# A change to a kernel

A Trainium2 kernel in raw Bass. Each change is traced through the code before it is run; then its result is given, and at the end why.

## The inputs

From the reference program:

~~~python
D_MODEL = 1024
BATCH = 1
SEQ = 256
DEPTH = 2
N_EVEN = (DEPTH + 1) // 2
N_ODD = DEPTH // 2
NORM_EPS = 1e-6
D_FF = 2816
CONV_WIDTH = D_MODEL // 2
CONV_GROUPS = 8
CONV_TAPS = 3
RWKV_WIDTH = D_MODEL - CONV_WIDTH
RWKV_HEAD = 64
RWKV_HEADS = RWKV_WIDTH // RWKV_HEAD
DECAY_RANK = 32
ICLR_RANK = 32
GATE_RANK = 96
RWKV_GN_EPS = 64e-5
RWKV_SHIFT_COLS = 3 * RWKV_WIDTH + DECAY_RANK + ICLR_RANK + GATE_RANK
EVEN_IN = 3 * CONV_WIDTH + RWKV_SHIFT_COLS
_RWKV_SPLITS = (RWKV_WIDTH, 2 * RWKV_WIDTH, 3 * RWKV_WIDTH,
                3 * RWKV_WIDTH + DECAY_RANK, 3 * RWKV_WIDTH + DECAY_RANK + ICLR_RANK)
MLA_HEADS = 8
Q_RANK = 384
KV_RANK = 256
NOPE_DIM = 128
ROPE_DIM = 64
V_DIM = 128
QK_DIM = NOPE_DIM + ROPE_DIM
ODD_IN = Q_RANK + KV_RANK + ROPE_DIM
ROPE_THETA = 10000.0
Q_BLOCK = 128
ATTN_SCALE = QK_DIM ** -0.5
DEPTH_2 = 1
CHUNK = 64
D_CONV = 512
CONV_WIDTH_2 = 31
N_HEADS = 8
HEAD_DIM = 64
D_ATTN = N_HEADS * HEAD_DIM
D_MIX = D_CONV + D_ATTN
EPS = 1e-6
def setup_inputs(seed=0):
    out = dict(first_inputs(seed))
    for name, value in second_inputs(seed + 1).items():
        if name != "x":
            out[name + "_2"] = value
    return out
def setup_inputs(seed=0):
    import zlib
    import numpy as np
    out = dict(_drawn_inputs(seed))
    spreads = {}
    factors = {'rwkv_w_up': 3.009,
     'rwkv_k_k': 4.663,
     'rwkv_k_a': 7.826,
     'rwkv_ln_w': 8.0,
     'rwkv_ln_b': 5.745,
     'mla_q_a_norm': 8.0,
     'mla_kv_a_norm': 8.0,
     'mla_q_norm': 8.0,
     'mla_k_norm': 8.0,
     'ffn1_norm_2': 3.399,
     'conv_b_2': 3.432,
     'conv_ln_b_2': 7.648,
     'out_norm_conv_2': 12.328,
     'ffn2_norm_2': 4.72,
     'mix_norm_2': 3.93,
     'conv_ln_g_2': 4.027,
     'out_norm_attn_2': 8.0}
    for name, (base, spread) in spreads.items():
        noise = np.random.default_rng([zlib.crc32(name.encode()), seed]).standard_normal(out[name].shape)
        drawn = base * np.exp(spread * noise) if base else spread * noise
        out[name] = __import__('jax').numpy.asarray(drawn.astype(out[name].dtype))
    for name, factor in factors.items():
        out[name] = (out[name] * factor).astype(out[name].dtype)
    return out
~~~

## The kernel

This version passes the check below. Parts that the changes do not touch are left out, as marked.

~~~python
from contextlib import ExitStack
import numpy as np
import concourse.bass as bass
from concourse import mybir
F32 = mybir.dt.float32
F32R = mybir.dt.float32r
I32 = mybir.dt.int32
ALU = mybir.AluOpType
ACT = mybir.ActivationFunctionType
X = mybir.AxisListType.X
P = 128
T = 256
D = 1024
KD = D // P
# ... lines 15 to 26 left out
LOG_W = float(np.exp(-0.5))
# ... lines 28 to 42 left out
    def done(self, instruction, name):
        self.finished += 1
        assert self.value[name] == self.finished, (name, self.value[name], self.finished)
        instruction.then_inc(self.sem, 1)
LEVELS = (2, 4, 8, 16, 32)
CONST_COLS = {}
# ... lines 49 to 84 left out
PARAM_COLS = {}
# ... lines 86 to 123 left out
def blocks(w, cols=P):
# ... lines 125 to 129 left out
def weight_units(a):
# ... lines 131 to 141 left out
    def ffn(gate, up, down):
# ... lines 143 to 199 left out
def build(nc, units_gu, units_dn, x_in, positions, constants, params, low_rank, final_gain, out, stages=STAGES):
    first_pair, n_units = [], 0
# ... lines 202 to 205 left out
    with ExitStack() as ctx:
# ... lines 207 to 215 left out
        h_hi, h_lo = sb("h_hi", [P, KD, T], F32R), sb("h_lo", [P, KD, T], F32R)
        silu = sb("silu", [P, 2, T])
# ... lines 218 to 232 left out
        banks = ctx.enter_context(nc.psum_tensor("banks", [P, 8, 512], F32))
        def const(name, n=P):
            return cst[0:n, CONST_COLS[name]]
        def pcol(name, i=0, n=P, at=0):
            c = PARAM_COLS[name].start + i
            return par[at:at + n, c:c + 1]
# ... lines 239 to 263 left out
        def landed(eng, sems, pair, p):
            eng.wait_ge(sems[p], 16 * (pair + 1))
# ... lines 266 to 268 left out
        def hi_gu(act, pair, p):
            landed(act, gu_landed, pair, p)
            count(act, gu_used, 2 * pair + p - 1)
            nc.scalar.copy(gu_hi[:, p, :], raw_gu[:, p, :]).then_inc(gu_hi_ready, 1)
        def hi_dn(act, pair, p, n=DN):
# ... lines 274 to 276 left out
        def lo_gu(dve, pair, p):
            dve.wait_ge(gu_hi_ready, 2 * pair + p + 1)
            nc.vector.tensor_tensor(gu_lo[:, p, :], raw_gu[:, p, :], gu_hi[:, p, :].bitcast(F32),
                                    ALU.subtract).then_inc(gu_lo_ready, 1)
        def lo_dn(dve, pair, p, n=DN):
            dve.wait_ge(dn_hi_ready, 2 * pair + p + 1)
            count(dve, dn_lo_ready, 2 * pair + p)
            nc.vector.tensor_tensor(dn_lo[:, p, 0:n], raw_dn[:, p, 0:n], dn_hi[:, p, 0:n].bitcast(F32),
                                    ALU.subtract).then_inc(dn_lo_ready, 1)
        def lo_dn_pool(pool, pair, p, n=DN):
            pool.wait_ge(dn_hi_ready, 2 * pair + p + 1)
            count(pool, dn_lo_ready, 2 * pair + p)
            nc.gpsimd.tensor_tensor(dn_lo[:, p, 0:n], raw_dn[:, p, 0:n], dn_hi[:, p, 0:n].bitcast(F32),
                                    ALU.subtract).then_inc(dn_lo_ready, 1)
# ... lines 291 to 301 left out
        def h_hi_act(act, s):
            for b in range(4):
                act.wait_ge(xT_ready, 4 * s + b + 1)
                for i in range(2):
                    k = 2 * b + i
                    ins = nc.scalar.activation(h_hi[:, k, :], banks[:, first_bank(s) + b, i * T:(i + 1) * T], ACT.Copy,
                                               scale=pcol("norms", s * KD + k))
# ... lines 309 to 313 left out
        def squares_act(act, s, t, loaded=False):
            if t == 0 and not loaded:
                nc.scalar.preload_act_table_set("natural_log_exp_and_others")
            if s == 0:
                act.wait_ge(x_loaded[t], 16)
            else:
                act.wait_ge(x_ready, 4 * s - 2 + 2 * t)
            nc.scalar.activation(xn[:, t, :], x[:, t, :], ACT.Square,
                                 accum_out=sumsq[:, t:t + 1]).then_inc(squares_ready, 1)
        def inverse_root_act(act, s):
# ... lines 324 to 327 left out
            nc.scalar.activation(rstd[:, :], rstd[:, :], ACT.Exp, scale=-0.5).then_inc(rstd_ready, 1)
# ... lines 329 to 364 left out
        def ffn_index(s):
            return sum(k == "ffn" for k in stages[:s])
        def add_to_x(dve, s):
            if s + 1 < len(stages) and stages[s] != "ffn":
                lo_gu(dve, first_pair[s + 1], 0)
            if stages[s] == "ffn":
                dve.wait_ge(half_ready, ffn_index(s) + 1)
            elif stages[s] == "fox":
                wait(dve, FX, "act", "rs_conv")
                wait(dve, FX, "dve", ("attn", 3))
            scale = rstd_half if stages[s] == "ffn" else FST["rs_conv"] if stages[s] == "fox" else None
            for t in range(2):
                for c in range(2):
                    if 2 * t + c < 3:
                        dve.wait_ge(quarters_summed, 3 * s + 2 * t + c + 1)
                    else:
                        dve.wait_ge(gu_used if stages[s] == "even" else dn_used, last_unit[s])
                    nc.vector.scalar_tensor_tensor(
                        out=x[:, t, c * 512:(c + 1) * 512], in0=banks[:, (0 if stages[s] == "mla" else 4) + 2 * t + c, :],
                        scalar=1.0 if scale is None else scale[:, t:t + 1],
                        in1=x[:, t, c * 512:(c + 1) * 512], op0=ALU.mult, op1=ALU.add).then_inc(x_ready, 1)
        def ffn_act(act, pair, p, f, ahead):
            hi_dn(act, pair, p)
            act.wait_ge(gate_ready, f + 1)
            nc.scalar.activation(silu[:, p, :], silu[:, p, :], ACT.Silu).then_inc(silu_ready, 1)
            act.wait_ge(act_ready, f + 1)
            nc.scalar.copy(act_hi[:, p, :], act32[:, p, :]).then_inc(act_hi_ready, 1)
            if ahead:
                hi_gu(act, pair + 1, p)
        def ffn_dve(dve, pair, p, f, ahead):
            dve.wait_ge(gu_used, 2 * pair + p + 1)
            nc.vector.tensor_tensor(silu[:, p, :], banks[:, p, 0:T], rstd_row, ALU.mult).then_inc(gate_ready, 1)
            dve.wait_ge(silu_ready, f + 1)
            nc.vector.tensor_tensor(act32[:, p, :], silu[:, p, :], banks[:, p, T:2 * T],
                                    ALU.mult).then_inc(act_ready, 1)
            dve.wait_ge(act_hi_ready, f + 1)
            nc.vector.tensor_tensor(act_lo[:, p, :], act32[:, p, :], act_hi[:, p, :].bitcast(F32),
                                    ALU.subtract).then_inc(act_lo_ready, 1)
            if ahead:
                lo_gu(dve, pair + 1, p)
        def ffn_up(pe, pair, p, f, norm=None):
            if norm == 0:
                pe.wait_ge(first_gate, 2)
            else:
                pe.wait_ge(gu_lo_ready, 2 * pair + p + 1)
            count(pe, act_ready, f - 1)
            for side in range(2):
                if norm == 0 and side == 1:
                    pe.wait_ge(gu_lo_ready, 1)
                for k in range(KD):
                    if norm is not None and side == 0 and k % 2 == 0:
                        pe.wait_ge(h_lo_ready, 4 * norm + k // 2 + 1)
                    w = slice((side * KD + k) * P, (side * KD + k + 1) * P)
                    ins = three_products(banks[:, p, side * T:(side + 1) * T],
                                         (gu_hi[:, p, w], gu_lo[:, p, w]), (h_hi[:, k, :], h_lo[:, k, :]),
                                         k == 0, k == KD - 1)
            ins.then_inc(gu_used, 1)
        def ffn_down(pe, pair, p, f, first, last):
            pe.wait_ge(dn_lo_ready, 2 * pair + p + 1)
            pe.wait_ge(act_lo_ready, f + 1)
            for t in range(2):
                tok = slice(t * P, (t + 1) * P)
                for c in range(2):
                    w = slice(c * 512, (c + 1) * 512)
# ... lines 429 to 433 left out
        def ffn_number(s):
            return FFN_UNITS * sum(k == "ffn" for k in stages[:s])
        HALF = FFN_UNITS // 2
        def ffn_all_act(act, s):
            b, f = first_pair[s], ffn_number(s)
            if s == 0:
                h_hi_act(act, s)
                landed(act, gu_landed, 0, 0)
                nc.scalar.copy(gu_hi[:, 0, UP_HALF], raw_gu[:, 0, UP_HALF]).then_inc(gu_hi_ready, 1)
                hi_gu(act, 0, 1)
                for t in range(2):
                    squares_act(act, s, t)
# ... lines 446 to 454 stand in the diff
                for p in range(early, 2):
                    hi_gu(act, b, p)
            nc.scalar.preload_act_table(ACT.Silu)
            rstd_row_act(act, s)
            first = 0
# ... lines 460 to 467 left out
            ffn_act(act, b + i, 0, f + 2 * i, s + 1 < len(stages))
            ffn_act(act, b + i, 1, f + 2 * i + 1, False)
        def ffn_all_dve(dve, s):
            b, f = first_pair[s], ffn_number(s)
            if s == 0:
# ... lines 473 to 475 left out
                nc.vector.tensor_tensor(gu_lo[:, 0, GATE_HALF], raw_gu[:, 0, GATE_HALF], gu_hi[:, 0, GATE_HALF].bitcast(F32),
                                        ALU.subtract).then_inc(first_gate, 1)
            h_lo_dve(dve, s)
            if s > 0 and stages[s - 1] in ("ffn", "mla", "fox"):
                lo_gu(dve, b, 1)
                rstd_row_dve(dve, s)
            else:
                if s == 0:
                    dve.wait_ge(gu_hi_ready, 1)
                    nc.vector.tensor_tensor(gu_lo[:, 0, UP_HALF], raw_gu[:, 0, UP_HALF], gu_hi[:, 0, UP_HALF].bitcast(F32),
                                            ALU.subtract).then_inc(gu_lo_ready, 1)
# ... lines 487 to 501 left out
            ffn_dve(dve, b + i, 0, f + 2 * i, s + 1 < len(stages))
            ffn_dve(dve, b + i, 1, f + 2 * i + 1, False)
            add_to_x(dve, s)
        def ffn_all_pool(pool, s):
            b = first_pair[s]
# ... lines 507 to 511 left out
        def ffn_all_pe(pe, s):
            b, f = first_pair[s], ffn_number(s)
# ... lines 514 to 524 left out
        def unit(s, u):
            return first_pair[s] + u // 2, u % 2
        def split_act(act, s, u, n=DN):
            if 2 * first_pair[s] + u + 1 < last_unit[s]:
                hi_gu(act, *unit(s, u + 1))
            hi_dn(act, *unit(s, u), n)
        def split_dve(dve, s, u, n=DN):
            if 2 * first_pair[s] + u + 1 < last_unit[s]:
                lo_gu(dve, *unit(s, u + 1))
            lo_dn(dve, *unit(s, u), n)
        def gu_weights(pe, s, u):
            pair, p = unit(s, u)
            pe.wait_ge(gu_lo_ready, 2 * pair + p + 1)
            return lambda a, n: (gu_hi[:, p, a:a + n], gu_lo[:, p, a:a + n])
        def dn_weights(pe, s, u):
            pair, p = unit(s, u)
            pe.wait_ge(dn_lo_ready, 2 * pair + p + 1)
# ... lines 542 to 546 left out
        def part_used(eng, s, u, part):
            eng.wait_ge((gu_used, dn_used)[part], 2 * first_pair[s] + u + 1)
# ... lines 549 to 557 left out
        D_AT = ((7, 0), (2, 0), (7, 256))
# ... lines 559 to 612 left out
        def rows64(g):
            return slice(64 * g, 64 * g + 64)
# ... lines 615 to 649 left out
        def even_act(act, s):
# ... lines 651 to 654 left out
            def evac(i):
                after(act, "pe", ("tile", i))
                if i < MIXED:
                    m = 96 if i in LOW_TILES else P
                    ins = nc.scalar.activation(tile_target(i), tile_place(i), ACT.Copy,
                                               scale=omu[0:m, mix_column(i):mix_column(i) + 1])
# ... lines 661 to 689 left out
            nc.scalar.activation(rstd[:, 1:2], rstd[:, 1:2], ACT.Exp, scale=-0.5).then_inc(rstd_ready, 1)
# ... lines 691 to 731 left out
            for name, slot, i, sign in (("e0", E0, 1, -1.0), ("em", EM, 0, 1.0), ("e1", E1, 0, -1.0)):
                done(nc.scalar.activation(c4(slot).rearrange("p j (m t) -> p j m t", m=2), sums[:, i], ACT.Exp,
                                          scale=sign * LOG_W), name)
# ... lines 735 to 817 left out
        def even_dve(dve, s):
            done = EV["dve"].done
            tt, ts, stt = nc.vector.tensor_tensor, nc.vector.tensor_scalar, nc.vector.scalar_tensor_tensor
# ... lines 821 to 823 left out
            cols = lambda name, n: par[:, PARAM_COLS[name].start:PARAM_COLS[name].start + n]
# ... lines 825 to 1029 left out
        def even_pe(pe, s):
            done = EV["pe"].done
            mm = nc.tensor.matmul
# ... lines 1033 to 1186 left out
            for n in range(3):
                m, c = divmod(n, 2)
                for j in range(4):
                    for g in range(2):
                        bank, at = D_AT[n]
# ... lines 1192 to 1262 left out
        def wait(eng, S, who, name):
            eng.wait_ge(S[who].sem, S[who].value[name])
# ... lines 1265 to 1338 left out
            def done(ins, name):
                MS["pool"].done(ins, name)
                pool.wait_ge(MS["pool"].sem, MS["pool"].finished)
# ... lines 1342 to 1430 left out
        def mla_act(act, s):
# ... lines 1432 to 1456 left out
            def hi_c(blocks, bank, at, gain):
                for i, j in enumerate(blocks):
                    ins = nc.scalar.activation(h_hi[:, j, :], banks[:, bank, (at + i) * T:(at + i + 1) * T], ACT.Copy,
                                               scale=gain[i])
# ... lines 1461 to 1480 left out
            def value(g, t):
                mla_there(act, s, ("v", g, t))
                done(nc.scalar.activation(v_mla[:, t, g * 512:(g + 1) * 512], banks[:, 6 + t, :], ACT.Copy,
                                          scale=MST["sig_kv"][:, t:t + 1]), ("v", g, t))
# ... lines 1485 to 1493 left out
            def queries(g, t):
                mla_there(act, s, ("q", g, t))
                wait(act, MS, "dve", ("ss_k", g, t))
                for i in range(2):
                    bank = 4 * g + 2 * t + i
# ... lines 1499 to 1510 left out
            def exponentials(g, i):
                wait(act, MS, "dve", ("shift", g, i))
                for hh in (2 * i, 2 * i + 1):
                    for b, cols in enumerate(BLOCKS_Q):
                        ins = nc.scalar.activation(probs[g][:, hh, cols], banks[:, 4 * g + hh, cols], ACT.Exp,
                                                   bias=softmax_cols(g, "shift")[:, hh, b:b + 1],
                                                   scale=of_heads["rs_q"][:, g, b, hh:hh + 1],
# ... lines 1518 to 1575 left out
        def mla_dve(dve, s):
            tt, ts, stt = nc.vector.tensor_tensor, nc.vector.tensor_scalar, nc.vector.scalar_tensor_tensor
# ... lines 1578 to 1703 left out
        def mla_pe(pe, s):
            done = MS["pe"].done
            mm = nc.tensor.matmul
            tokens = lambda t: slice(t * P, (t + 1) * P)
# ... lines 1708 to 1825 left out
            def attend(g):
                for i in range(2):
                    wait(pe, MS, "dve", ("probs", g, i))
                    for hh in (2 * i, 2 * i + 1):
                        for c in range(3):
                            ins = nc.tensor.transpose(banks[:, 4 * g + hh, c * P:(c + 1) * P],
                                                      probs[g][:, hh, c * P:(c + 1) * P], ident)
                    done(ins, ("probsT", g, i))
                for i in range(2):
                    wait(pe, MS, "act", ("probsT", g, i))
                    for hh in (2 * i, 2 * i + 1):
                        h = 4 * g + hh
                        o = banks[:, 4 * g + 2 * i, hh % 2 * T:(hh % 2 + 1) * T]
                        pt = probsT[g][:, hh, :]
                        mm(o, v_mla[:, 0, h * P:(h + 1) * P], pt[:, 0:T], start=True, stop=False)
                        ins = mm(o[:, P:T], v_mla[:, 1, h * P:(h + 1) * P], pt[:, T:3 * P], start=False, stop=True)
# ... lines 1842 to 1864 left out
        MIX["mla"] = {"pe": mla_pe, "act": mla_act, "dve": mla_dve, "pool": mla_pool, "early": mla_early_pool}
# ... lines 1866 to 1875 left out
        u_pad, acc, k_ch, q_ch, sq_o = (by_block(Fx[n]) for n in ("u_pad", "acc", "kT", "qT", "sq"))
# ... lines 1877 to 1882 left out
        fox_mask, select_r = (act_hi[:, :, :].rearrange("p a t -> p (a t)")[:, c] for c in (slice(0, 3 * P), slice(3 * P, 3 * P + 8)))
        fox_ident, c_rows = (act_lo[:, :, :].rearrange("p a t -> p (a t)")[:, c] for c in (slice(0, P), slice(P, 4 * P)))
        at, FST = 0, {}
        for name, n in (("rstd8", 2), ("z", 16), ("low", 16), ("soft", 16), ("bn", 12), ("mv", 4), ("rs_var", 2), ("rs_attn", 2),
# ... lines 1887 to 1894 left out
        def fox_names():
            halves = lambda name, g: [(name, g, 0), (name, g, 1)]
            pe = [("ag", 0), ("uT", 0), "fT", ("kT", 0), ("kT", 1), "cum", "q", ("qT", 0), ("qT", 1)]
            pe += halves("scores", 0) + [("uT", 1)] + halves("scores", 1)
            pe += halves("probsT", 0) + halves("probsT", 1) + [("o", 0), ("o", 1)]
            pe += [("accT", 0), ("accT", 1), "ss_attn", ("yT", 0), ("yT", 1), "attn_rows", "ss_conv"]
            act = ["rstd8", ("sig", 0), ("uT", 0), "diag", "k", "f", "exp_f", "ln_f", ("kT", 0), ("kT", 1), "c_hi", "q", ("qT", 0),
# ... lines 1902 to 1908 stand in the diff
            score = lambda g, i: [("max", g, i), ("shift", g, i)]
            dve = [("u", 0)] + taps(0, 0, A[3]) + ["z", "nabs", "low"] + taps(0, A[3], A[4]) + ["logf"] + taps(0, A[4], A[5])
# ... lines 1911 to 1917 stand in the diff
            return {"pe": pe, "act": act, "dve": dve, "pool": pool}
        FX = stage_steps("fox", fox_names())
        fox_consts, fox_mask_ready = sem("fox_consts"), sem("fox_mask_ready")
        def fox_there(eng, s, name):
            ends = {"k": (2, 0), "f": (2, 1), ("ag", 1): (5, 0), "v": (6, 1)}
# ... lines 1923 to 1933 left out
        def fox_pool(pool, s):
            pool.wait_ge(fox_consts, 16)
            pool.wait_ge(x_ready, 4 * s)
            nc.gpsimd.tensor_copy(select_r, select)
            nc.gpsimd.tensor_copy(fox_ident, ident)
            nc.gpsimd.tensor_scalar(fox_mask, const("causal"), -1.0e30, None, ALU.max).then_inc(fox_mask_ready, 1)
        def fox_act(act, s):
            done = FX["act"].done
            cp = nc.scalar.copy
            hi_gu(act, *unit(s, 1))
            hi_dn(act, *unit(s, 0))
            nc.scalar.preload_act_table_set("natural_log_exp_and_others")
            h_hi_act(act, s)
            for t in range(2):
                squares_act(act, s, t, loaded=True)
            inverse_root_act(act, s)
            act.wait_ge(rstd_ready, rstds_before(s) + 2)
            done(nc.scalar.activation(FST["rstd8"], rstd[:, :], ACT.Copy, scale=FOX_SCALE), "rstd8")
            hi_dn(act, *unit(s, 1))
            hi_gu(act, *unit(s, 2))
            hi_dn(act, *unit(s, 2), 64)
            def sigmoids(i):
                fox_there(act, s, ("ag", i))
                for t in range(2):
                    ins = nc.scalar.activation(sig[:, t, i * T:(i + 1) * T], banks[:, 4 + 2 * i + t, T:2 * T], ACT.Sigmoid,
                                               scale=rstd[:, t:t + 1])
# ... lines 1960 to 1963 left out
            def tokens_scaled(name, dst, bank, scale):
                fox_there(act, s, name)
                for t in range(2):
                    ins = nc.scalar.activation(dst[:, t, :], banks[:, bank + t, :], ACT.Copy, scale=scale[:, t:t + 1])
                done(ins, name)
            def turned(name, dst, bank):
                for b in range(2):
                    wait(act, FX, "pe", (name, b))
                    done(cp(dst[:, 2 * b:2 * b + 2, :].rearrange("p j t -> p (j t)"), banks[:, bank + b, :]), (name, b))
            def exponentials(g, i):
                wait(act, FX, "dve", ("shift", g, i))
                for hh in (2 * i, 2 * i + 1):
                    for b, cols in enumerate(BLOCKS_Q):
                        ins = nc.scalar.activation(f_probs[g][:, hh, cols], banks[:, hh, cols], ACT.Exp,
                                                   bias=softmax_cols(g, "shift")[:, hh, b:b + 1],
                                                   accum_out=softmax_cols(g, "sum")[:, hh, b:b + 1])
                done(ins, ("exp", g, i))
            def normalized(g, i):
                wait(act, FX, "dve", ("recip", g, i))
                for hh in (2 * i, 2 * i + 1):
                    for b, cols in enumerate(BLOCKS_Q):
                        part = f_probs[g][:, hh, cols]
                        ins = nc.scalar.activation(part, part, ACT.Copy, scale=softmax_cols(g, "max")[:, hh, b:b + 1])
                done(ins, ("probs", g, i))
            def turned_probs(g, i):
                wait(act, FX, "pe", ("probsT", g, i))
                b = probs_bank(g, i)
                done(cp(f_probsT[g][:, 2 * i:2 * i + 2, :], banks[:, b:b + 2, 0:3 * P]), ("probsT", g, i))
            def outputs(g):
# ... lines 1993 to 2002 stand in the diff
                done(nc.scalar.activation(dst, dst, ACT.Exp, scale=-0.5), "rs_" + name)
            sigmoids(0)
            wait(act, FX, "pool", "pads")
            u_turned(0)
            hi_gu(act, *unit(s, 3))
            hi_dn(act, *unit(s, 3))
            for n in range(2 * PE_TAPS):
                tap, j = OWN_TAPS + n // 2, 2 + n % 2
                ins = nc.scalar.activation(tap_diag[:, n, :], ident, ACT.Copy, scale=pcol("long_w", 4 * tap + j))
            done(ins, "diag")
            tokens_scaled("k", k_tok, 6, rstd)
            hi_gu(act, *unit(s, 4))
# ... lines 2015 to 2021 left out
            hi_gu(act, *unit(s, 5))
            turned("kT", k_ch, 0)
            wait(act, FX, "pe", "cum")
            for at, n in ((0, P), (P, 2 * P)):
                ins = nc.scalar.activation(c_rows[:, at:at + n], banks[:, 2, 256:256 + n], ACT.Copy, scale=-1.0)
# ... lines 2027 to 2029 left out
            hi_gu(act, *unit(s, 6))
            turned("qT", q_ch, 2)
# ... lines 2032 to 2038 left out
            hi_gu(act, *unit(s, 7))
            u_turned(1)
            hi_dn(act, *unit(s, 7))
            nc.scalar.preload_act_table_set("natural_log_exp_and_others")
# ... lines 2043 to 2046 left out
            normalized(1, 1)
            turned_probs(0, 1)
            hi_gu(act, *unit(s, 8))
            tokens_scaled("v", v_fox, 4, rstd)
            turned_probs(1, 0)
# ... lines 2052 to 2057 stand in the diff
            column_roots("var", mean_var[:, :, 1], FST["rs_var"], 1.0)
            wait(act, FX, "pe", "ss_attn")
            column_roots("attn", banks[:, 7, 0:2], FST["rs_attn"], 1.0 / RW)
            hi_dn(act, *unit(s, 9))
            for b in range(2):
                wait(act, FX, "pe", ("yT", b))
                for i in range(2):
                    j = 2 * b + i
                    ins = nc.scalar.activation(z_ch[:, j, :], banks[:, 6 + b, i * T:(i + 1) * T], ACT.Silu,
                                               scale=pcol("cln_g", j), bias=pcol("cln_b", j))
            done(ins, "silu")
            wait(act, FX, "act", "silu")
# ... lines 2070 to 2075 stand in the diff
            tt, ts, stt = nc.vector.tensor_tensor, nc.vector.tensor_scalar, nc.vector.scalar_tensor_tensor
            done = FX["dve"].done
            h_lo_dve(dve, s)
            lo_dn(dve, *unit(s, 0))
            lo_gu(dve, *unit(s, 1))
            lo_dn(dve, *unit(s, 1))
            lo_gu(dve, *unit(s, 2))
            def gated(i):
                wait(dve, FX, "act", ("sig", i))
                for t in range(2):
                    ins = stt(out=u_tok[:, t, i * T:(i + 1) * T], in0=banks[:, 4 + 2 * i + t, 0:T], scalar=rstd[:, t:t + 1],
                              in1=sig[:, t, i * T:(i + 1) * T], op0=ALU.mult, op1=ALU.mult)
                done(ins, ("u", i))
            def taps(i, first, last):
                for tap in range(first, last):
                    for j in (2 * i, 2 * i + 1):
                        w, src = pcol("long_w", 4 * tap + j), u_pad[:, j, tap:tap + T]
                        if tap == 0:
                            ins = ts(acc[:, j, :], src, w, pcol("long_b", j), ALU.mult, ALU.add)
                        else:
                            wait(dve, FX, "dve", ("tap", tap - 1, j))
                            ins = stt(out=acc[:, j, :], in0=src, scalar=w, in1=acc[:, j, :], op0=ALU.mult, op1=ALU.add)
                        done(ins, ("tap", tap, j))
            def shifts(g, i):
                wait(dve, FX, "pe", ("scores", g, i))
                heads = slice(2 * i, 2 * i + 2)
                for b, cols in enumerate(BLOCKS_Q):
                    ins = nc.vector.reduce_max(softmax_cols(g, "max")[:, heads, b:b + 1],
                                               banks[:, 2 * i:2 * i + 2, cols], X)
                done(ins, ("max", g, i))
                wait(dve, FX, "dve", ("max", g, i))
                done(ts(softmax_cols(g, "shift")[:, heads, :], softmax_cols(g, "max")[:, heads, :], -1.0, None, ALU.mult),
                     ("shift", g, i))
            def reciprocals(g, i):
                wait(dve, FX, "act", ("exp", g, i))
                heads = slice(2 * i, 2 * i + 2)
# ... lines 2112 to 2123 stand in the diff
            wait(dve, FX, "act", ("uT", 0))
            taps(0, 0, A[0])
            lo_gu(dve, *unit(s, 3))
            taps(0, A[0], A[1])
            lo_dn(dve, *unit(s, 3))
            taps(0, A[1], A[2])
            lo_gu(dve, *unit(s, 4))
            taps(0, A[2], A[3])
            wait(dve, FX, "pe", "fT")
            eight = lambda ap, t: ap[:, 8 * t:8 * t + 8]
            for t in range(2):
                ins = stt(out=eight(FST["z"], t), in0=banks[:, 3, 8 * t:8 * t + 8], scalar=rstd[:, t:t + 1],
# ... lines 2136 to 2138 left out
            done(stt(out=FST["soft"], in0=FST["z"], scalar=-1.0, in1=FST["z"], op0=ALU.mult, op1=ALU.min), "nabs")
            done(ts(FST["low"], FST["z"], 0.0, None, ALU.min), "low")
            lo_dn(dve, *unit(s, 4))
            taps(0, A[3], A[4])
            wait(dve, FX, "act", "ln_f")
            twice = lambda ap: ap.rearrange("p (t i c) -> p t i c", t=2, i=1).to_broadcast([P, 2, 2, 8])
            wait(dve, FX, "pool", "pads")
            wait(dve, FX, "dve", "low")
            done(tt(logf.rearrange("p t (i c) -> p t i c", c=8)[:, :, 0:5:4, :], twice(FST["low"]), twice(FST["soft"]),
                    ALU.subtract), "logf")
            lo_gu(dve, *unit(s, 5))
            taps(0, A[4], A[5])
            wait(dve, FX, "act", "c_hi")
            for at, n in ((0, P), (P, 2 * P)):
                ins = stt(out=c_rows[32:40, at:at + n], in0=banks[32:40, 2, 256:256 + n], scalar=-1.0,
                          in1=c_rows[32:40, at:at + n].bitcast(F32), op0=ALU.mult, op1=ALU.subtract)
            done(ins, "c_lo")
            lo_dn(dve, *unit(s, 5))
            taps(0, A[5], A[6])
            lo_gu(dve, *unit(s, 6))
            shifts(0, 0)
            taps(0, A[6], A[7])
            shifts(0, 1)
            taps(0, A[7], A[8])
# ... lines 2163 to 2165 left out
            taps(0, A[8], A[9])
            gated(1)
            taps(0, A[9], A[10])
            wait(dve, FX, "act", ("uT", 1))
            taps(1, 0, B[0])
            shifts(1, 0)
            taps(1, B[0], B[1])
# ... lines 2173 to 2177 left out
            taps(1, B[1], B[2])
            outputs(0)
            taps(1, B[2], B[3])
            outputs(1)
            lo_gu(dve, *unit(s, 8))
            taps(1, B[3], B[4])
# ... lines 2184 to 2189 left out
            wait(dve, FX, "act", "rs_var")
            for t in range(2):
                done(ts(y_tok[:, t, :], banks[:, 4 + t, :], mean_var[:, t, 0:1], FST["rs_var"][:, t:t + 1],
                        ALU.subtract, ALU.mult), ("yn", t))
            lo_dn(dve, *unit(s, 8))
            lo_gu(dve, *unit(s, 9))
            for j in range(4):
                wait(dve, FX, "act", ("hi_conv", j))
                done(stt(out=h_lo[:, j, :], in0=z_ch[:, j, :], scalar=pcol("out_conv", j), in1=h_hi[:, j, :].bitcast(F32),
                         op0=ALU.mult, op1=ALU.subtract), ("lo_conv", j))
            lo_dn(dve, *unit(s, 9))
            wait(dve, FX, "act", "rs_attn")
            wait(dve, FX, "pe", "attn_rows")
            for t in range(2):
                for c in range(2):
                    half = x[:, t, c * 512:(c + 1) * 512]
                    done(stt(out=half, in0=banks[:, 2 * t + c, :], scalar=FST["rs_attn"][:, t:t + 1], in1=half,
                             op0=ALU.mult, op1=ALU.add), ("attn", 2 * t + c))
            add_to_x(dve, s)
        def fox_pe(pe, s):
            done = FX["pe"].done
            mm = nc.tensor.matmul
            tokens = lambda t: slice(t * P, (t + 1) * P)
            gained_pe(pe, s)
            def block(k, t):
                return h_hi[:, k, tokens(t)], h_lo[:, k, tokens(t)]
            def project(bank, ks, w, base, n=512):
                for i, k in enumerate(ks):
                    for t in range(2):
                        ins = three_products(banks[:, bank + t, 0:n], block(k, t), w(base + i * n, n), k == 0, k == KD - 1)
# ... lines 2220 to 2224 left out
            def turn(bank, at, source):
                for t in range(2):
                    ins = nc.tensor.transpose(banks[:, bank, at + t * P:at + (t + 1) * P], source[:, t], ident)
                return ins
            def turn_u(i):
                wait(pe, FX, "dve", ("u", i))
                for jj in range(2):
                    ins = turn(6 * i, jj * T, u_tok[:, :, i * T + jj * P:i * T + (jj + 1) * P])
                done(ins, ("uT", i))
            def turn_heads(name, source, bank):
                wait(pe, FX, "act", name[0])
                for b in range(2):
                    for jj in range(2):
                        ins = turn(bank + b, jj * T, source[:, :, (2 * b + jj) * P:(2 * b + jj + 1) * P])
# ... lines 2239 to 2256 left out
            for t in range(2):
                ins = nc.tensor.transpose(banks[:, 3, 8 * t:8 * t + 8], f_rows[:, tokens(t)], ident[0:HEADS, 0:HEADS])
# ... lines 2259 to 2265 left out
            mm(banks[:, 2, 256:512], logf[:, 0, :], upto, start=True, stop=False)
            done(mm(banks[:, 2, 256 + P:512], logf[:, 1, :], upto[:, 0:P], start=False, stop=True), "cum")
            w = gu(4)
            done(project(4, (6, 7), w, 0), "q")
            project(6, (0, 1), w, 1024).then_inc(gu_used, 1)
            wait(pe, FX, "dve", "c_lo")
            turn_heads("qT", q_tok, 2)
            project(6, (2, 3), dn(4), 0).then_inc(dn_used, 1)
            def scores(g):
# ... lines 2275 to 2289 stand in the diff
                for hh in range(2):
                    for c in range(3):
                        ins = nc.tensor.transpose(banks[:, probs_bank(g, i) + hh, c * P:(c + 1) * P],
                                                  f_probs[g][:, 2 * i + hh, c * P:(c + 1) * P], ident)
                done(ins, ("probsT", g, i))
            def attend(g):
                wait(pe, FX, "act", ("probsT", g, 1))
# ... lines 2297 to 2303 stand in the diff
                done(ins, ("o", g))
            def out_row(first_bank_, k, w, base, first, last):
                for t in range(2):
                    for c in range(2):
# ... lines 2308 to 2312 left out
            def column_sums(bank, source, name):
                for t in range(2):
                    for j in range(4):
                        ins = mm(banks[:, bank, t:t + 1], source[:, j, tokens(t)], const("ones")[:, 0:1], start=j == 0,
# ... lines 2317 to 2333 left out
            turn_probs(1, 0)
            turn_probs(1, 1)
            wait(pe, FX, "act", "v")
            attend(0)
            attend(1)
# ... lines 2339 to 2346 stand in the diff
                    nc.tensor.transpose(banks[:, 4 + t, j * P:(j + 1) * P], acc[:, j, tokens(t)], ident)
                for n in range(2 * PE_TAPS):
                    tap, j = OWN_TAPS + n // 2, 2 + n % 2
                    mm(banks[:, 4 + t, j * P:(j + 1) * P], u_pad[:, j, tap + t * P:tap + (t + 1) * P], tap_diag[:, n, :],
                       start=n == 0, stop=False)
            wait(pe, FX, "dve", ("tap", OWN_TAPS - 1, 3))
            for t in range(2):
# ... lines 2354 to 2360 stand in the diff
            wait(pe, FX, "act", "rs_attn")
            wait(pe, FX, "dve", ("yn", 1))
            for b in range(2):
                for jj in range(2):
                    ins = turn(6 + b, jj * T, y_tok[:, :, (2 * b + jj) * P:(2 * b + jj + 1) * P])
# ... lines 2366 to 2378 left out
        MIX["fox"] = {"pe": fox_pe, "act": fox_act, "dve": fox_dve, "pool": fox_pool, "early": fox_early_pool}
        block = ctx.enter_context(nc.Block())
        @block.sync
        def _(sp):
            for t in range(2):
                sp.dma_start(x[:, t, :], x_in[:, t, :]).then_inc(x_loaded[t], 16)
            def load(pair, p):
                count(sp, gu_lo_ready, 2 * pair + p - 1)
                sp.dma_start(raw_gu[:, p, :], units_gu[bass.ds(2 * pair + p, 1), :, :].rearrange("a p n -> p (a n)")
                             ).then_inc(gu_landed[p], 16)
                count(sp, dn_lo_ready, 2 * pair + p - 1)
                sp.dma_start(raw_dn[:, p, :], units_dn[bass.ds(2 * pair + p, 1), :, :].rearrange("a p n -> p (a n)")
# ... lines 2391 to 2395 left out
            rest = slice(CONST_COLS["ones"].stop, CONSTS)
            sp.dma_start(cst[:, rest], constants[:, rest]).then_inc(consts_loaded, 16)
            sp.dma_start(lora[:, :, :], low_rank).then_inc(consts_loaded, 16)
            with sp.Fori(1, n_units // 2) as pair:
                load(pair, 0)
                load(pair, 1)
            sp.wait_ge(x_ready, 4 * len(stages) - 4)
            sp.dma_start(gain_row, final_gain.to_broadcast([P, D])).then_inc(gain_loaded, 16)
            sp.wait_ge(x_ready, 4 * len(stages) + 2)
# ... lines 2405 to 2407 left out
        def _(pool):
# ... lines 2409 to 2411 left out
            for s, kind in enumerate(stages):
                if kind == "ffn":
                    if s + 1 < len(stages) and "early" in MIX.get(stages[s + 1], {}):
                        pool.wait_ge(consts_loaded, 32)
                        MIX[stages[s + 1]]["early"](pool, s + 1)
# ... lines 2417 to 2421 left out
        def _(act):
            early = slice(0, CONST_COLS["ones"].stop)
            act.dma_start(cst[:, early], constants[:, early]).then_inc(ident_loaded, 16)
            act.dma_start(par[:, :], params).then_inc(params_loaded, 16)
            nc.scalar.preload_act_table_set("natural_log_exp_and_others")
            act.wait_ge(params_loaded, 16)
            act.wait_ge(eps_ready, 3)
            for s, kind in enumerate(stages):
                if kind == "ffn":
# ... lines 2431 to 2433 left out
            rstd_of(act, len(stages))
        @block.vector
        def _(dve):
            dve.wait_ge(params_loaded, 16)
            dve.wait_ge(ident_loaded, 16)
            for s, kind in enumerate(stages):
# ... lines 2440 to 2486 left out
~~~

## The check

Each version is built for the chip and then run in the instruction-level simulator with its race detector on. The run must end, and the outputs must be finite and agree with the reference within bounds. A version can fail by a data race, a semaphore race, a deadlock, NaN or inf, wrong values, a read of memory that it has not written, or a refusal by the build. The simulator fills memory that was never written with NaN and refuses most reads of bytes that still belong to an earlier tile. The race detector takes semaphore waits and drains, with what follows from them, as order. Queue order serves between TensorE's matmuls and transposes, except in the row-tile case below; on another engine it does not order a compute instruction's write after an earlier compute instruction's read, whatever the distance. It also counts as data races, when nothing orders them, two engines on one PSUM bank and 32-partition quadrant, reads included; two matmuls from different row tiles of one tiling mode into one bank and quadrant; and two Pool instructions in which different Q7 cores both read or both write the same 16 partitions, the cores being counted from each operand's start partition. A wait on an engine's compute instruction covers its earlier compute instructions. Most reads of SBUF or PSUM bytes last written under another tensor's name are refused, padding included.

## Change 1, to the kernel above

~~~diff
--- before.py
+++ after.py
@@ -446,9 +446,9 @@
                 inverse_root_act(act, s)
             else:
                 early = 2 if stages[s - 1] != "even" else 1
-                for p in range(stages[s - 1] == "ffn", early):
+                for p in range(stages[s - 1] in ("ffn", "fox"), early):
                     hi_gu(act, b, p)
-                squares_act(act, s, 0)
+                squares_act(act, s, 0, loaded=stages[s - 1] == "fox")
                 h_hi_act(act, s)
                 squares_act(act, s, 1)
                 inverse_root_act(act, s)
@@ -1902,7 +1902,7 @@
                    ("qT", 1)]
             act += halves("exp", 0) + halves("probs", 0) + [("sig", 1), ("uT", 1)] + halves("exp", 1)
             act += [("probsT", 0, 0)] + halves("probs", 1) + [("probsT", 0, 1), "v"] + halves("probsT", 1)
-            act += [("o", 0), ("o", 1), "ln_var", "rs_var", "ln_attn", "rs_attn", "silu"]
+            act += [("hi_attn", j) for j in range(4)] + ["sq_attn", "ln_var", "rs_var", "ln_attn", "rs_attn", "silu"]
             act += [("hi_conv", j) for j in range(4)] + ["sq_conv", "ln_conv", "rs_conv"]
             taps = lambda i, a, b: [("tap", tap, j) for tap in range(a, b) for j in (2 * i, 2 * i + 1)]
             A, B = TAP_SPLIT
@@ -1911,7 +1911,8 @@
             dve += ["c_lo"] + taps(0, A[5], A[6]) + score(0, 0) + taps(0, A[6], A[7]) + score(0, 1) + taps(0, A[7], A[8])
             dve += halves("recip", 0) + taps(0, A[8], A[9]) + [("u", 1)] + taps(0, A[9], A[10])
             dve += taps(1, 0, B[0]) + score(1, 0) + taps(1, B[0], B[1]) + score(1, 1) + halves("recip", 1)
-            dve += taps(1, B[1], B[2]) + [("lo_attn", 0)] + taps(1, B[2], B[3]) + [("lo_attn", 1)] + taps(1, B[3], B[4])
+            dve += taps(1, B[1], B[2]) + [("lo_attn", 0), ("lo_attn", 1)] + taps(1, B[2], B[3])
+            dve += [("lo_attn", 2), ("lo_attn", 3)] + taps(1, B[3], B[4])
             dve += [("bn", 0), ("bn", 1), ("mv", 0), ("mv", 1), ("yn", 0), ("yn", 1)]
             dve += [("lo_conv", j) for j in range(4)] + [("attn", b) for b in range(4)]
             pool = ["pads"]
@@ -1993,10 +1994,8 @@
                 wait(act, FX, "pe", ("o", g))
                 for jj in range(2):
                     j = 2 * g + jj
-                    nc.scalar.activation(h_hi[:, 4 + j, :], banks[:, 6 + g, jj * T:(jj + 1) * T], ACT.Copy,
-                                         scale=pcol("out_attn", j))
-                done(nc.scalar.activation(sq_o[:, 2 * g:2 * g + 2, :].rearrange("p j t -> p (j t)"), banks[:, 6 + g, :],
-                                          ACT.Square), ("o", g))
+                    done(nc.scalar.activation(h_hi[:, 4 + j, :], banks[:, (6, 4)[g] + jj, 0:T], ACT.Copy,
+                                              scale=pcol("out_attn", j)), ("hi_attn", j))
             def column_roots(name, src, dst, scale):
                 done(nc.scalar.activation(dst, src, ACT.Ln, scale=scale, bias=eps_col[:, 0:1]), "ln_" + name)
                 wait(act, FX, "act", "ln_" + name)
@@ -2052,6 +2051,9 @@
             turned_probs(1, 1)
             outputs(0)
             outputs(1)
+            for g in range(2):
+                ins = nc.scalar.activation(sq_o[:, 2 * g:2 * g + 2, :], banks[:, (6, 4)[g]:(6, 4)[g] + 2, 0:T], ACT.Square)
+            done(ins, "sq_attn")
             hi_dn(act, *unit(s, 8))
             hi_gu(act, *unit(s, 9))
             wait(act, FX, "dve", ("mv", 1))
@@ -2070,6 +2072,8 @@
             for j in range(4):
                 done(nc.scalar.activation(h_hi[:, j, :], z_ch[:, j, :], ACT.Copy, scale=pcol("out_conv", j)), ("hi_conv", j))
             done(nc.scalar.activation(sq_z, z_ch, ACT.Square), "sq_conv")
+            nc.scalar.preload_act_table_set("natural_log_exp_and_others")
+            hi_gu(act, first_pair[s + 1], 0)
             wait(act, FX, "pe", "ss_conv")
             column_roots("conv", banks[:, 0, 0:2], FST["rs_conv"], 1.0 / RW)
         def fox_dve(dve, s):
@@ -2112,12 +2116,11 @@
                 done(nc.vector.reciprocal(softmax_cols(g, "max")[:, heads, :], softmax_cols(g, "sum")[:, heads, :]),
                      ("recip", g, i))
             def outputs(g):
-                wait(dve, FX, "act", ("o", g))
                 for jj in range(2):
                     j = 2 * g + jj
-                    ins = stt(out=h_lo[:, 4 + j, :], in0=banks[:, 6 + g, jj * T:(jj + 1) * T], scalar=pcol("out_attn", j),
-                              in1=h_hi[:, 4 + j, :].bitcast(F32), op0=ALU.mult, op1=ALU.subtract)
-                done(ins, ("lo_attn", g))
+                    wait(dve, FX, "act", ("hi_attn", j))
+                    done(stt(out=h_lo[:, 4 + j, :], in0=banks[:, (6, 4)[g] + jj, 0:T], scalar=pcol("out_attn", j),
+                             in1=h_hi[:, 4 + j, :].bitcast(F32), op0=ALU.mult, op1=ALU.subtract), ("lo_attn", j))
             A, B = TAP_SPLIT
             gated(0)
             lo_dn(dve, *unit(s, 2), 64)
@@ -2275,15 +2278,16 @@
                 for i in range(2):
                     if g:
                         wait(pe, FX, "act", ("exp", 0, i))
-                    for hh in (2 * i, 2 * i + 1):
+                    pair = (2 * i, 2 * i + 1)
+                    for hh in pair:
                         h = 4 * g + hh
-                        r, j = rows64(h % 2), h // 2
-                        bank = banks[:, hh, :]
-                        mm(bank[:, 0:3 * P], select_r[:, h:h + 1].to_broadcast([P, P]), c_rows[:, :],
+                        mm(banks[:, hh, 0:3 * P], select_r[:, h:h + 1].to_broadcast([P, P]), c_rows[:, :],
                            start=True, stop=False)
-                        mm(bank[:, 0:3 * P], fox_ident, fox_mask, start=False, stop=False)
-                        mm(bank[:, 0:P], q_ch[r, j, tokens(0)], k_ch[r, j, tokens(0)], start=False, stop=False)
-                        ins = mm(bank[:, P:3 * P], q_ch[r, j, tokens(1)], k_ch[r, j, :], start=False, stop=True)
+                        mm(banks[:, hh, 0:3 * P], fox_ident, fox_mask, start=False, stop=False)
+                    for q, keys, cols in ((0, slice(0, P), slice(0, P)), (1, slice(0, T), slice(P, 3 * P))):
+                        for hh in pair:
+                            r, j = rows64(hh % 2), 2 * g + i
+                            ins = mm(banks[:, hh, cols], q_ch[r, j, tokens(q)], k_ch[r, j, keys], start=False, stop=q == 1)
                     done(ins, ("scores", g, i))
             def turn_probs(g, i):
                 wait(pe, FX, "act", ("probs", g, i))
@@ -2297,7 +2301,7 @@
                 for i in range(2):
                     for hh in (2 * i, 2 * i + 1):
                         h = 4 * g + hh
-                        o = banks[rows64(h % 2), 6 + g, i * T:(i + 1) * T]
+                        o = banks[rows64(h % 2), (6, 4)[g] + i, 0:T]
                         pt = f_probsT[g][:, hh, :]
                         mm(o, v_fox[:, 0, h * 64:(h + 1) * 64], pt[:, 0:T], start=True, stop=False)
                         ins = mm(o[:, P:T], v_fox[:, 1, h * 64:(h + 1) * 64], pt[:, T:3 * P], start=False, stop=True)
@@ -2339,8 +2343,11 @@
             wait(pe, FX, "dve", ("lo_attn", 0))
             w = gu(7)
             out_row(0, 4, w, 0, True, False)
+            wait(pe, FX, "dve", ("lo_attn", 1))
             out_row(0, 5, w, D, False, False).then_inc(gu_used, 1)
             wait(pe, FX, "act", "diag")
+            wait(pe, FX, "act", "sq_attn")
+            wait(pe, FX, "dve", ("lo_attn", 3))
             wait(pe, FX, "dve", ("tap", LONG_TAPS - 1, 1))
             for t in range(2):
                 for j in range(2):
@@ -2354,7 +2361,6 @@
                 for j in (2, 3):
                     ins = mm(banks[:, 4 + t, j * P:(j + 1) * P], acc[:, j, tokens(t)], ident, start=False, stop=j == 3)
                 done(ins, ("accT", t))
-            wait(pe, FX, "dve", ("lo_attn", 1))
             out_row(0, 6, dn(7), 0, False, False).then_inc(dn_used, 1)
             column_sums(7, sq_o, "ss_attn")
             w = gu(8)
~~~

### Trace

1. The hunks in order.
- `ffn_all_act`: after a "fox" stage `hi_gu(act, b, 0)` is skipped, and so is the table preload in `squares_act`.
- ACT names: `("o", g)` become `("hi_attn", 0..3)` and `"sq_attn"`.
- DVE names: `("lo_attn", 0..3)`, two per `outputs`.
- ACT `outputs`: reads `banks[:, (6, 4)[g] + jj, 0:T]`, one `done` per j; the Square leaves.
- New Square loop over banks 6:8 and 4:6 into `sq_o`, `done` as "sq_attn".
- After "sq_conv": a table preload and `hi_gu(act, first_pair[s + 1], 0)`.
- DVE `outputs`: waits on `("hi_attn", j)` per j and reads the new banks.
- PE `scores`: matmuls of two heads interleaved, banks `hh`.
- PE `attend`: output in bank `(6, 4)[g] + i`, columns 0:T.
- PE: new waits on `("lo_attn", 1)`, "sq_attn", `("lo_attn", 3)`.
- PE: the later wait on `("lo_attn", 1)` removed.

2. Does the order of `done` calls match the names? ACT runs `outputs(0)`, `outputs(1)`, giving hi_attn 0, 1, 2, 3, then "sq_attn", then "ln_var". DVE runs `taps(1, B[1], B[2])`, `outputs(0)` (lo_attn 0, 1), `taps(1, B[2], B[3])`, `outputs(1)` (lo_attn 2, 3), `taps(1, B[3], B[4])`. Both match the lists, so the assert in `done` holds. No printed line still waits on ACT's `("o", g)`.

3. Bank map. j = 2g + jj lands in banks 6, 7, 4, 5 for j = 0, 1, 2, 3. PE writes heads 2i and 2i+1 of group g to bank `(6, 4)[g] + i`, rows 0:64 and 64:128. Writer and readers agree. Each head opens with `start=True` on its own two quadrants, and each bank now holds one group per quadrant, so no written-bits are cleared under an open group.

4. Are banks 4 and 5 free when `attend(1)` writes them? `tokens_scaled("v", v_fox, 4, rstd)` reads banks 4 and 5 on ACT. PE runs `wait(pe, FX, "act", "v")` before `attend(0)`, which covers that read and ACT's earlier ones. `attend(1)` opens with `wait(pe, FX, "act", ("probsT", 1, 1))`, the last `turned_probs`, so whichever banks `probs_bank` names have been read. `attend(0)` opens with a wait on `("probsT", 0, 1)` and now also writes bank 7. The body of `probs_bank` is left out, so whether `turned_probs(1, i)` still reads bank 7 then is not settled by the printed lines.

5. ACT and DVE on one bank. The old code had ACT do both Copies and the Square of bank 6 + g, and only then `done(..., ("o", g))`; DVE waited on that name before its own reads of the bank. That wait is removed. Is the new Square ordered against DVE's reads?

ACT queue, in order:
- Copy of bank 6, increments to hi_attn 0.
- Copy of bank 7, hi_attn 1.
- wait on PE `("o", 1)`.
- Copy of bank 4, hi_attn 2.
- Copy of bank 5, hi_attn 3.
- Square of `banks[:, 6:8, 0:T]`.
- Square of `banks[:, 4:6, 0:T]`, "sq_attn".

DVE queue, in order:
- wait hi_attn 0, `stt` reading bank 6, all 128 partitions.
- wait hi_attn 1, `stt` reading bank 7.
- taps.
- wait hi_attn 2, read bank 4.
- wait hi_attn 3, read bank 5.

6. Test each direction for bank 5. DVE's read follows hi_attn 3. The two Squares come directly after that instruction on ACT, and the diff shows no wait between `outputs(1)` and the `for g in range(2)` loop. DVE waits on hi_attn 3, not on "sq_attn", so its read is not ordered after the Square. The Square is issued with nothing that could know of `("lo_attn", 3)`, since that step itself follows hi_attn 3 and ACT waits on nothing in between. The same holds for bank 4, where lo_attn 2 follows hi_attn 2, later than ACT's last wait.

7. Banks 6 and 7. ACT's last wait before the Squares is PE's `("o", 1)`. PE reaches it through `wait(pe, FX, "act", ("probsT", 1, 1))`; its first wait on `("lo_attn", 0)` comes after `attend(1)`. So no chain carries lo_attn 0 or 1 to ACT before the Square of banks 6:8. DVE's reads there wait on hi_attn 0 and 1 only. All four banks have an ACT read and a DVE read on the same quadrants with no order. The Trainium skill, "PSUM — Partial Sum Buffer", states that ScalarE and VectorE reading one bank and quadrant together raises the collision error, reads against reads included, and the check counts such a pair as a data race. The missing order is in the wait structure, so it is there on every schedule. The new PE waits on "sq_attn" and `("lo_attn", 3)` order PE after both readers, not the readers with each other.

8. PE after the readers. The transposes into `banks[:, 4 + t, ...]` overwrite the banks of group 1; both new waits precede them. `out_row(0, 5, ...)` reads block 5 of `h_lo`, covered by `("lo_attn", 1)`. `out_row(0, 6, ...)` lost its wait, and `("lo_attn", 3)` earlier on PE covers blocks 6 and 7. `column_sums(7, sq_o, "ss_attn")` writes bank 7 and reads `sq_o` after "sq_attn" and lo_attn 3. These close.

9. `scores`. For g = 0, i = 0: heads 0 and 1 write banks 0 and 1, with `q_ch` and `k_ch` read at rows 0:64 and 64:128, j = 0. For g = 1, i = 1: hh = 2, 3, j = 3, equal to the old `h // 2` for h = 6, 7; `hh % 2` equals `h % 2`. Each bank is still written by a single 64-row tile plus the full-height matmuls, so two row tiles of one mode never share a bank. `start=True` opens each bank once, before the accumulations. Values are unchanged.

10. The moved `hi_gu(act, first_pair[s + 1], 0)`. With b = `first_pair[s + 1]`, it waits for the load and for `gu_used` at 2b − 1, meaning unit 8 of this stage is used. Unit 9's copy came earlier, so `gu_hi_ready` still counts in order, and `ffn_all_act` now runs `range(True, 2)`, only p = 1: one increment per unit. The load needs `gu_lo_ready` at 2b − 1, met by `lo_gu(dve, *unit(s, 8))`. Whether PE increments `gu_used` for unit 8 before needing anything later from ACT lies in left-out lines; "sq_conv" is already done by then. `first_pair[s + 1]` needs a stage after "fox"; `STAGES` is left out, though the inputs carry `ffn2_norm_2`.

11. Tables. The preload after "sq_conv" precedes the Ln and Exp of `column_roots("conv", ...)`, and the next stage's Square and Exp follow with no other set printed in between, so `loaded=True` is consistent. The Square's operands, `[128, 2, 256]` in PSUM and in `sq_o`, match in shape.

12. Weighing. The build should succeed: names, shapes and operands are consistent. The first certain fault is that of steps 5 to 7: ACT's Squares into `sq_o` and DVE's `stt` into `h_lo[:, 4 + j, :]` read banks 6, 7, 4 and 5 with no wait between them. The open points on bank 7 in step 4 and on `gu_used` in step 10 rest on unprinted lines and rank below it; the first would also be a data race, the second comes later. The forecast is a PSUM bank conflict reported as a data race in the "fox" stage.

Verdict before the run: it fails with a data race (chance of passing: 4 in 100).

### Result

The version failed with a data race.

~~~text
PsumBankConflict: PSUM bank conflict (core 0): Activation READ(banks) and the earlier DVE READ(banks) both use PSUM bank 6, partitions 0-31, and nothing orders them: the earlier instruction is DVE instruction #897 and engine Activation is only synchronized with DVE instructions through #881.
Prior Instruction I-2894 : DVE TensorScalarPtr wait:S[fox_act_steps]>=30 out=[dt.float32r@h_lo_set+1024:[[2048, 128], [1, 256]]] in=[dt.float32@banks_set+3072:[[4096, 128], [1, 256]], dt.float32@par_set+397:[[409, 128], [1, 1]], dt.float32@h_hi_set+1024:[[2048, 128], [1, 256]]] op0=AluOpType.mult reverse0=False op1=AluOpType.subtract reverse1=False apply_transpose=False is_tensor_scalar_addr=False is_scalar_tensor_tensor=True is_tensor_tensor_scan=False negate_second_output=False  update:S[fox_dve_steps]++1
Current Instruction I-1534 : ACT Activation out=[dt.float32@arena_set+16000:[[21672, 128], [1, 512]]] in=[dt.float32@banks_set+3072:[[4096, 128], [512, 2], [1, 256]], 0, 1, 0] func=ActivationFunctionType.Square 
~~~

## Trying a fix

Steps 5 to 7 found this: the message's I-1534 is ACT's Square, I-2894 DVE's `stt` (#897) on bank 6, and ACT knows DVE only through #881. ACT must wait for `("lo_attn", 3)` before the loop, since that covers all four banks and keeps the per-block split.

~~~diff
--- before.py
+++ after.py
@@ -2052,4 +2052,5 @@
             outputs(0)
             outputs(1)
+            wait(act, FX, "dve", ("lo_attn", 3))
             for g in range(2):
                 ins = nc.scalar.activation(sq_o[:, 2 * g:2 * g + 2, :], banks[:, (6, 4)[g]:(6, 4)[g] + 2, 0:T], ACT.Square)
~~~

The wait covers DVE's four reads, so both Squares follow them. It closes no printed cycle: `("lo_attn", 3)` needs `("hi_attn", 3)`, already issued, and earlier DVE work. Bank 7 looks safe: a two-bank read from `probs_bank` that holds bank 7 holds bank 6 too, which the passing kernel already wrote there. The moved `hi_gu` and its `gu_used` count, partly on left-out lines, remain the likeliest second fault. Chance of passing: 85 in 100.

The patched version passed the check.

The run confirms that the one wait orders the readers; the patched version was not run on a chip. It cures the fault and keeps the whole change. The first Square needs only `("lo_attn", 1)`, so its overlap with DVE's reads of banks 4 and 5 is given up. PE's own wait on `("lo_attn", 3)` now follows from "sq_attn" as well.

## Why change 1 failed

The rule comes from the check and from the Trainium skill, "PSUM — Partial Sum Buffer": two engines that use one bank and quadrant at the same time collide, reads against reads included, and the check asks for an order between them. A chip would be harmed where the two reads overlap, by status 1004 and wrong read data.

In the original kernel the Square carried `done(..., ("o", g))` and DVE waited on that name, so ACT's reads had finished first.

The trace in hindsight. The forecast was right. Step 7 decided it, by finding no chain from `("lo_attn", 0)` to ACT; the message names the bank 6 pair. Steps 4 and 10 rested on left-out lines (`probs_bank`, the `gu_used` increment of unit 8, `STAGES`) and left them open. Step 4 need not have left bank 7 open: by the argument under the fix, the printed read of two banks in `turned_probs` and the passing kernel's write of bank 6 after the same waits settle it. The patched version keeps those lines unchanged and passes, so these three doubts close for the check: no race on bank 7, no deadlock at the moved `hi_gu`, and a stage follows "fox". The conflicts on banks 7, 4 and 5 in steps 6 and 7 follow from the code but were not reported; the added wait covers them.

To carry over. When a PSUM read on ScalarE is moved behind the increment that releases a VectorE read of the same bank and quadrant, check that a wait orders the two readers. Waits added on TensorE for both readers do not order them with each other.
